# A change to a kernel

A Trainium2 kernel in raw Bass. Each change is traced through the code before it is run; then its result is given, and at the end why.

## The inputs

From the reference program:

~~~python
D_MODEL = 1024
BATCH = 1
SEQ = 512
DEPTH = 1
N_META = 16
BLOCK = 128
PAD = BLOCK - N_META
CHUNK = 64
HG_HEADS = D_MODEL // 128
HG_DK = 128
HG_DV = 128
HG_KDIM = HG_HEADS * HG_DK
HG_WIDTH = HG_HEADS * HG_DV
DA_HEADS = D_MODEL // 128
DA_D = 64
DA_WIDTH = DA_HEADS * 2 * DA_D
ROPE_DIM = DA_D // 4
ROPE_THETA = 500000.0
EPS = 1e-6
PROJ_SIZES = (HG_KDIM, HG_KDIM, HG_WIDTH, HG_WIDTH,
              DA_WIDTH, DA_WIDTH, DA_WIDTH, DA_WIDTH, D_MODEL, D_MODEL)
PROJ_WIDTH = sum(PROJ_SIZES)
kernel_name = "hgrn2_diffattn_gated_hybrid"
_drawn_inputs = setup_inputs
def setup_inputs(seed: int = 0) -> dict:
    key = jax.random.key(seed)
    ks = jax.random.split(key, 14)
    f32 = jnp.float32
    nrm = lambda k, shape, s: jax.random.normal(k, shape, f32) * s
    return {
        "x": nrm(ks[0], (BATCH, SEQ, D_MODEL), 1.0),
        "meta_tokens": nrm(ks[1], (N_META, D_MODEL), 1.0),
        "norm_g": 1.0 + nrm(ks[2], (DEPTH, D_MODEL), 0.02),
        "w_in": nrm(ks[3], (DEPTH, D_MODEL, PROJ_WIDTH), D_MODEL ** -0.5),
        "hg_lb_logits": nrm(ks[4], (DEPTH + 1, HG_KDIM), 0.5),
        "hg_norm_g": 1.0 + nrm(ks[5], (DEPTH, HG_DV), 0.02),
        "da_lambda": nrm(ks[6], (DEPTH, 4, DA_D), 0.1),
        "da_norm_g": 1.0 + nrm(ks[7], (DEPTH, 2 * DA_D), 0.02),
        "w_branch_a": nrm(ks[8], (DEPTH, HG_WIDTH, D_MODEL), HG_WIDTH ** -0.5),
        "w_branch_b": nrm(ks[9], (DEPTH, DA_WIDTH, D_MODEL), DA_WIDTH ** -0.5),
        "w_out": nrm(ks[10], (DEPTH, D_MODEL, D_MODEL), D_MODEL ** -0.5),
        "final_g": 1.0 + nrm(ks[11], (D_MODEL,), 0.02),
    }
def setup_inputs(seed=0):
    import zlib
    import numpy as np
    out = dict(_drawn_inputs(seed))
    spreads = {}
    factors = {'norm_g': 3.44, 'hg_norm_g': 8.0, 'da_norm_g': 8.0, 'final_g': 2.827}
    for name, (base, spread) in spreads.items():
        noise = np.random.default_rng([zlib.crc32(name.encode()), seed]).standard_normal(out[name].shape)
        drawn = base * np.exp(spread * noise) if base else spread * noise
        out[name] = __import__('jax').numpy.asarray(drawn.astype(out[name].dtype))
    for name, factor in factors.items():
        out[name] = (out[name] * factor).astype(out[name].dtype)
    return out
~~~

## The kernel

This version passes the check below. Parts that the changes do not touch are left out, as marked.

~~~python
import numpy as np
import concourse.bass as bass
from concourse import mybir
F32 = mybir.dt.float32
F32R = mybir.dt.float32r
BF16 = mybir.dt.bfloat16
U8 = mybir.dt.uint8
ALU = mybir.AluOpType
ACT = mybir.ActivationFunctionType
AX = mybir.AxisListType
P = 128
D = 1024
# ... lines 13 to 15 left out
KT = D // P
HEADS = D // P
# ... lines 18 to 25 left out
NEG = -1e30
HUGE = 3e38
LEVELS = [1 << i for i in range(7)]
X_ORDER = (0, 1, CH, 2, 3)
HQ, HF, HI, HZ, AQ, AK, AV, AZ, GA, GB = (i * D for i in range(10))
UNIT = 1024
BLK = 512
SLOTS = 8
RAW = 2
UNITS = 4
COLS = (HI, HZ, AV, AZ)
PAIRS = ((HF, HQ), (AK, AQ))
PARTS = 7
PER_HEAD = 2 * UNITS + 2 * PARTS
# ... lines 40 to 45 stand in the diff
B0 = G0 + PARTS * GATES
ORDER = [(d, 0) for d in range(4)] + [(d, 1) for d in range(4)] + [(d, j) for d in range(4, KT) for j in range(2)]
BRANCH_UNITS = len(ORDER)
ALL_UNITS = BRANCH_UNITS + 8
Y_BANKS = ((3, 0, 1, 2), (4, 5, 6, 7))
OUT_BANKS = ((3, 4, 0, 5), (1, 6, 2, 7))
SLOTS_A_HEAD = 8 * UNITS + 4 * PARTS
# ... lines 53 to 59 stand in the diff
    q, k = np.arange(P)[:, None], np.arange(P)[None, :]
    bias = np.zeros((P, SEQ), np.float32)
    bias[:, SEQ - P:] = np.where(k <= q, np.float32(0), np.float32(NEG))
    masks = np.zeros((P, len(LEVELS), 2, 2, P // 2), np.uint8)
    s = np.arange(P)[:, None]
    j = np.arange(P // 2)[None, :]
    for i, m in enumerate(LEVELS):
        for back in range(2):
            t = (j // m) * 2 * m + m * (1 - back) + j % m
            masks[:, i, back, :, :] = ((s // (2 * m) == t // (2 * m)) & ((s // m) % 2 == back))[:, None, :]
    half = ROPE_DIM // 2
    inv = np.float32(ROPE_THETA) ** (-np.arange(half, dtype=np.float32) * np.float32(2.0) / np.float32(ROPE_DIM))
    ang = np.arange(TOK, dtype=np.float32)[None, :] * inv.astype(np.float32)[:, None]
    cos, sin = np.cos(ang), np.sin(ang)
# ... lines 74 to 79 left out
def build(nc, x, meta_tokens, norm_g, w_in, lb_logits, hg_norm_g, da_lambda, da_norm_g,
# ... lines 81 to 87 left out
    uT_hi, o = at("uT_hi", [P, KT, TOK], F32R, base)
    uT_lo, o = at("uT_lo", [P, KT, TOK], F32R, o)
    t_hi, o = at("t_hi", [P, 4, KT // 2, SEQ // 2], F32R, o)
    t_raw, _ = at("t_raw", [P, 4, KT // 2, SEQ // 2], F32, o)
    t_lo, o = at("t_lo", [P, 4, KT // 2, SEQ // 2], F32R, o)
    w_raw, o = at("w_raw", [P, RAW, UNIT], F32, o)
# ... lines 94 to 99 left out
    oa, o = at("oa", [P, KT, SEQ], F32, region_o)
    oa_lo, _ = at("oa_lo", [P, KT, SEQ], F32R, region_o)
    region_ob = o
    ob, o = at("ob", [P, KT, SEQ], F32, region_ob)
    ob_lo, _ = at("ob_lo", [P, KT, SEQ], F32R, region_ob)
# ... lines 105 to 126 left out
    on = st
# ... lines 128 to 151 left out
    w_raw2, o2 = at("w_raw2", [P, RAW, UNIT], F32, region_r)
    w_sum2, _ = at("w_sum2", [P, BLK], F32, o2)
    t_m, o2 = at("t_m", [P, 2, SEQ], F32, o2)
    oa_hi, o2 = at("oa_hi", [P, KT, SEQ], F32R, o2)
    tg, o2 = at("tg", [P, 2 * GATES, SEQ], F32, o2)
    assert o2 <= o
    m_hi, o2 = at("m_hi", [P, KT, SEQ], F32R, base)
    m_lo, o2 = at("m_lo", [P, KT, SEQ], F32R, o2)
    ob_hi, o2 = at("ob_hi", [P, KT, SEQ], F32R, base + 33792)
# ... lines 161 to 175 left out
    PAIR = ps[:, 0:2, 0:TOK // 2]
# ... lines 177 to 183 left out
    w_loaded = [sem(f"w_loaded{i}") for i in range(2 * RAW)]
# ... lines 185 to 187 left out
    sums, pair_hi, pair_lo = sem("sums"), sem("pair_hi"), sem("pair_lo")
    base_loaded = [sem(f"base_loaded{i}") for i in range(2)]
    s1_added, s3_added, adds_begun = sem("s1_added"), sem("s3_added"), sem("adds_begun")
    unit_neg, part_neg = sem("unit_neg"), sem("part_neg")
    unit_added = [sem(f"unit_added{i}") for i in range(3)]
    part_added = [sem(f"part_added{i}") for i in range(2)]
    p1_saved, p5_saved, comb, c11_taken, k_tanh, g_tanh = (sem(n) for n in ("p1_saved", "p5_saved", "comb", "c11_taken", "k_tanh", "g_tanh"))
    t1_sum, t3_sum, t_hi_ready, t_ready = sem("t1_sum"), sem("t3_sum"), sem("t_hi_ready"), sem("t_ready")
    t2_sum, t4_sum = sem("t2_sum"), sem("t4_sum")
# ... lines 197 to 211 left out
    meta_scored, scores_seen = sem("meta_scored"), sem("scores_seen")
    nb_ready, exp_done, p_ready, pT_ready = sem("nb_ready"), sem("exp_done"), sem("p_ready"), sem("pT_ready")
    y_taken, m_sum, mhi_ready, mlo_ready = (sem(n) for n in ("y_taken", "m_sum", "mhi_ready", "mlo_ready"))
    o_done, o_taken, o_sq, o_half, o_gained, o_ms, o_rstd, y_left, y_right = (sem(n) for n in (
        "o_done", "o_taken", "o_sq", "o_half", "o_gained", "o_ms", "o_rstd", "y_left", "y_right"))
    def made(h, i):
        return FIRST + PER_HEAD * h + i + 1
    def blk(a, i):
        i %= SLOTS
        return a[:, i // 2, i % 2 * BLK:(i % 2 + 1) * BLK]
    def raw_at(r):
        return w_raw[:, r, :] if r < RAW else w_raw2[:, r - RAW, :]
    def sum_at(r):
        return (w_sum if r < RAW else w_sum2)[:, :]
# ... lines 226 to 232 stand in the diff
    def unit_hi(act, r, loads, slot, free, negate=False):
        act.wait_ge(w_loaded[r], 16 * loads)
        if free is not None:
            act.wait_ge(w_used, free)
        act.activation(w_hi[:, slot, :], raw_at(r), ACT.Copy).then_inc(hi_ready, 1)
        if negate:
            act.activation(w_lo[:, slot, :], raw_at(r), ACT.Copy, scale=-1.0).then_inc(unit_neg, 1)
    def unit_lo(eng, n, r, slot, ready):
        eng.wait_ge(hi_ready, n)
        eng.tensor_tensor(w_lo[:, slot, :], raw_at(r), w_hi[:, slot, :].bitcast(F32), ALU.subtract).then_inc(ready, 1)
    def half_hi(act, half, loads, free):
        act.wait_ge(w_loaded[0], 16 * loads)
        act.wait_ge(w_used, free)
        act.activation(blk(w_hi, half), w_raw[:, 0, half * BLK:(half + 1) * BLK], ACT.Copy)             .then_inc((hi_first, hi_ready)[half], 1)
    def half_lo(dve, half, ready):
        dve.wait_ge((hi_first, hi_ready)[half], ready)
        ins = dve.tensor_tensor(blk(w_lo, half), w_raw[:, 0, half * BLK:(half + 1) * BLK], blk(w_hi, half).bitcast(F32),
                                ALU.subtract)
        if half == 1:
            ins.then_inc(lo_ready, 1)
    def part_hi(act, q, j, r, loads, i, free):
        if j in (5, 6):
            act.wait_ge(sums, 2 * q + j - 4)
        elif j == 1:
            act.wait_ge(s1_added, 16 * q + 16)
        elif j == 2:
            act.wait_ge(s3_added, 16 * q + 16)
        else:
# ... lines 261 to 267 stand in the diff
        dve.tensor_tensor(blk(w_lo, i), part_src(r, j), blk(w_hi, i).bitcast(F32), ALU.subtract).then_inc(pair_lo, 1)
# ... lines 269 to 279 stand in the diff
    def walk(t, at_e, *dims):
        return bass.AP(t.tensor, t.offset + at_e, [list(t.ap[0])] + [list(d) for d in dims])
    HALF = SEQ // 2
    def backwards(a, k):
        return walk(a[:, k, :], META + HALF + P - 1, (P, CH // 2), (-1, P))
    def first_half(t, m):
        return walk(t, 0, (HALF + m, 2), (2 * m, HALF // (2 * m)), (1, m))
    def second_half(t, m):
        return walk(t, m, (HALF - m, 2), (2 * m, HALF // (2 * m)), (1, m))
    def hg(h, step):
        return HG * (h + 1) + HG_STEPS.index(step) + 1
    def atn(h, step):
        return AT * (h + 1) + AT_STEPS.index(step) + 1
# ... lines 293 to 303 left out
    with block:
        @block.sync
        def _(sp):
            def load(r, src):
                sp.dma_start(raw_at(r), src.rearrange("u p n -> p (u n)")).then_inc(w_loaded[r], 16)
            def columns(h, col, r):
                load(r, w_in[bass.ds(h + col // P, 1), :, :])
            def base_21(h, col, r):
                sp.dma_start(sum_at(r), w_in[bass.ds(h + col // P, 1), :, 0:BLK].rearrange("u p n -> p (u n)")) \
                    .then_inc(base_loaded[r // RAW], 16)
            def units_of_head(h):
                sp.wait_ge(lo_ready, UNITS + h + 1)
                sp.sem_inc(slot_free, 1)
                columns(h, AV, 0)
                sp.wait_ge(unit_added[0], 16 * h + 16)
                sp.sem_inc(slot_free, 1)
                columns(h, AZ, 1)
            def pair_of_head(h, r, h_next, cols):
# ... lines 322 to 325 left out
                else:
                    sp.wait_ge(pair_lo, LOWS * q)
                    sp.sem_inc(slot_free, 1)
                columns(h_next, cols[0], 0)
                base_21(h_next, cols[1], 0)
                if r == 0:
                    sp.wait_ge(unit_added[2], 16 * h + 16)
                else:
                    sp.wait_ge(part_added[1], 16 * q)
                sp.sem_inc(slot_free, 1)
                columns(h_next, cols[1], 1)
            for i in range(CH):
                sp.dma_start(x_in[:, i, :], x[i * P:(i + 1) * P, :]).then_inc(x_loaded[i], 16)
                if i == 1:
                    columns(0, HF, 0)
            columns(0, HQ, 1)
# ... lines 342 to 352 left out
            columns(0, AK, 0)
            sp.wait_ge(lo_ready, 2)
            columns(0, AQ, 1)
            sp.wait_ge(lo_ready, 3)
            columns(0, HI, 0)
            sp.wait_ge(lo_ready, 4)
            columns(0, HZ, 1)
            with sp.Fori(0, HEADS - 1) as h:
                units_of_head(h)
                pair_of_head(h, 0, h + 1, PAIRS[0])
                pair_of_head(h, 1, h + 1, PAIRS[1])
                sp.wait_ge(pair_lo, LOWS * 2 * (h + 1))
                sp.sem_inc(slot_free, 1)
                columns(h + 1, HI, 0)
                sp.wait_ge(part_added[1], 32 * h + 32)
                sp.sem_inc(slot_free, 1)
                columns(h + 1, HZ, 1)
            units_of_head(HEADS - 1)
            pair_of_head(HEADS - 1, 0, 0, (GA, GB))
# ... lines 372 to 393 stand in the diff
            for half in range(2):
                for c in range(4):
                    u = BRANCH_UNITS + 4 * half + c
                    sp.wait_ge(lo_ready, UNITS + HEADS + u - 3)
                    load(u % 4, w_out[4 * half + c:4 * half + c + 1, :, :])
                if half == 0:
                    for i in range(CH):
                        sp.dma_start(x_res[:, i, :], x[i * P:(i + 1) * P, :]).then_inc(xres_loaded, 16)
            for i in range(CH):
                for half, ready in enumerate((y_left, y_right)):
                    sp.wait_ge(ready, i + 1)
                    sp.dma_start(out[i * P:(i + 1) * P, 512 * half:512 * (half + 1)],
                                 y_out[:, i, 512 * half:512 * (half + 1)]).then_inc(stored, 16)
            sp.wait_ge(stored, 16 * 2 * CH)
        @block.gpsimd
        def _(pool):
# ... lines 410 to 422 left out
            def add_s3(q, r, loads):
# ... lines 424 to 426 left out
                pool.dma_start(raw_at(r + 1)[:, 0:BLK], raw_at(r)[:, 0:BLK], accum_op=ALU.add).then_inc(s3_added, 16)
            def add_s1(q, r, loads):
                bases = q + 1
                if isinstance(q, int) and q >= 2 * HEADS:
                    bases = 2 * HEADS + (q - 2 * HEADS) // 2 + 1 if r == 0 else (q - 2 * HEADS) // 2 + 1
                pool.wait_ge(base_loaded[r // RAW], 16 * bases)
                pool.wait_ge(w_loaded[r + 1], 16 * loads)
                pool.sem_inc(adds_begun, 1)
                pool.dma_start(sum_at(r), raw_at(r + 1)[:, BLK:], accum_op=ALU.add).then_inc(s1_added, 16)
            def add_part(q, j, r, i):
                pool.wait_ge(part_neg, 2 * q + j - 2)
                pool.sem_inc(adds_begun, 1)
                pool.dma_start(blk(w_lo, i), part_src(r, j), accum_op=ALU.add).then_inc(part_added[j - 3], 16)
            def rstd_pow(n):
                pool.wait_ge(ms_ready, n)
                pool.tensor_tensor(rstd[:, 0:CH], ms[:, 0:CH], half_neg[:, 0:CH], ALU.pow).then_inc(rstd_ready, 1)
            def head(h, last):
                def low(r, j):
                    add_part(2 * h + r, j, 0, 2 * UNITS + PARTS * r + j)
                add_unit(h, 0, 1, 1)
                add_unit(h, 1, 0, 2)
                add_unit(h, 2, 1, 3)
                add_s1(2 * h, 0, UNITS * h + 5)
                add_s3(2 * h, 0, UNITS * h + 5)
                low(0, 3)
                low(0, 4)
                add_s1(2 * h + 1, 0, UNITS * h + 6)
                add_s3(2 * h + 1, 0, UNITS * h + 6)
# ... lines 455 to 472 stand in the diff
                    add_s3(q + 1, r, loads)
            for t in range(CH):
                pool.wait_ge(o_ms, t + 1)
                pool.tensor_tensor(rstd[:, t:t + 1], ms[:, t:t + 1], half_neg[:, 0:1], ALU.pow).then_inc(o_rstd, 1)
        @block.tensor
        def _(pe):
            def three(dst, w, rhs, start, stop):
                pe.matmul(dst, w[0], rhs[0], start=start, stop=False, skip_group_check=True)
                pe.matmul(dst, w[0], rhs[1], start=False, stop=False, skip_group_check=True)
                return pe.matmul(dst, w[1], rhs[0], start=False, stop=stop, skip_group_check=True)
            def turn_x(n):
                i = X_ORDER[n]
                pe.wait_ge(x_normed, n + 1)
# ... lines 486 to 489 left out
                for k in range(KT):
# ... lines 491 to 507 left out
            def section(s, slot, ks):
                for k in ks:
                    w = tuple(a[:, slot, k * P:(k + 1) * P] for a in (w_hi, w_lo))
                    if s in (0, 1, 4):
                        for b in range(2):
                            last = three(recurrent_out(s, b), w, recurrent_in(s, b, k), k == 0 and (s, b) != (1, 1),
                                         k == KT - 1)
                    elif s % 2 == 0:
                        for b in range(2):
                            rhs = tuple(a[:, k, b * (TOK // 2):(b + 1) * (TOK // 2)] for a in (uT_hi, uT_lo))
                            last = three(PAIR[:, b, :], w, rhs, k == 0, k == KT - 1)
                    else:
                        rhs = tuple(a[:, k, META:TOK] for a in (uT_hi, uT_lo))
                        last = three(bank(2), w, rhs, k == 0, k == KT - 1)
                    if k % 4 == 3:
                        last.then_inc(w_used, 1)
# ... lines 524 to 535 left out
            def part(q, j, half, i, lo_done, meta):
# ... lines 537 to 545 left out
                for k in (2 * half, 2 * half + 1):
                    if j in (0, 3):
                        dst = bank(0)[:, from_:META + HALF]
                        rhs = tuple(a[:, (0 if j == 0 else KT // 2) + k, from_:META + HALF] for a in (uT_hi, uT_lo))
                    elif j == 6:
                        dst = bank(2)[:, 0:HALF]
                        rhs = tuple(a[:, KT // 2 + k, META + HALF:TOK] for a in (uT_hi, uT_lo))
# ... lines 553 to 556 left out
                    last = three(dst, w, rhs, j in (0, 1, 2, 5) and k == 0, k == KT // 2 - 1)
                if half == 1:
                    last.then_inc(w_used, 1)
            def pair_part(h, r, step, last_head):
                q, j = 2 * h + r, step // 2
                if step == 0:
                    if r == 0:
                        pe.wait_ge(sec_taken, UNITS * h + UNITS + 3)
                    else:
                        pe.wait_ge(comb, 10 + 10 * h + 2)
                elif step == 2:
                    if r == 0:
                        pe.wait_ge(sec_taken, UNITS * h + UNITS + 4)
                    else:
# ... lines 571 to 576 stand in the diff
                pe.wait_ge(u_ready_lo, (3, NT)[half])
                for k in range(KT):
                    last = three(recurrent_out(s, half), tuple(a[:, s + 3 & 3, k * P:(k + 1) * P] for a in (w_hi, w_lo)),
                                 recurrent_in(s, half, k), k == 0, k == KT - 1)
                    if half == 1 and k % 4 == 3:
                        last.then_inc(w_used, 1)
            pe.wait_ge(ident_in, 16)
            turn_x(0)
            turn_x(1)
            pe.wait_ge(rows_ready, 48)
            pe.transpose(bank(3)[:, 256:256 + 2 * HEADS + 2], rows_in[:, :], ident[0:2 * HEADS + 2, 0:2 * HEADS + 2]) \
                .then_inc(pe_pre, 1)
            turn_x(2)
            turn_x(3)
# ... lines 591 to 595 left out
            for s in range(2, UNITS):
                pe.wait_ge(lo_ready, s + 1)
                pe.wait_ge(sec_taken, s - 1)
                section(s, s + 3 & 3, range(KT))
            def level(h, e):
# ... lines 601 to 609 left out
                if e > 2:
                    last = e - 1 if level_bank(e - 1) == level_bank(e) else e - 2
                    pe.wait_ge(lvl_taken, 7 * h + last)
# ... lines 613 to 688 left out
                for j in range(b + 1):
                    pe.transpose(bank(B_T)[:, j * P:(j + 1) * P], p[:, META + j * P:META + (j + 1) * P],
                                 ident[:, :])
                dst = bank(B_T if b < CH - 1 else B_A)[0:META, 3 * P:]
                pe.transpose(dst, p[:, 0:META], ident[:, :]).then_inc(at_done, 1)
            def attend(h, b):
                pe.wait_ge(pT_ready, 4 * h + b + 1)
                dst = bank(B_A)[:, b * P:(b + 1) * P]
                for j in range(b + 1):
                    pe.matmul(dst, pT[:, j, :], v_b[:, j, :], start=(j == 0), stop=False)
                pe.matmul(dst, pT[:, CH, :], v_b[:, CH, :], start=False, stop=True) \
                    .then_inc(at_done, 1)
            def head(h, last):
                for t in range(SLOTS_A_HEAD):
# ... lines 703 to 710 stand in the diff
                            level(h, e)
                    for b in range(2):
                        if t == AT_AT[f"s{b}"]:
                            scores(h, b)
                    if t == HG_AT["keys"]:
                        keys_token_major(h)
                    if t == AT_AT["values"]:
                        pe.wait_ge(sec_taken, UNITS * h + UNITS + 3)
                        pe.wait_ge(og_ready, 2 * h + 2)
                        values_token_major(vT_b, B_T, at_done)
                    if t == HG_AT["values"]:
                        pe.wait_ge(ktok_ready, h + 1)
                        values_token_major(vT_a, B_HG, hg_done)
                    if t == HG_AT["sums"]:
                        state_sums(h)
                    if t == HG_AT["out"]:
                        outputs(h)
                    if t == HG_AT["turn"]:
# ... lines 729 to 741 left out
            for n in range(GATES):
                q = 2 * HEADS + n
                for j in range(PARTS):
                    if j < 3:
                        pe.wait_ge(comb, 10 + 5 * q - (3, 0, 2)[j])
                    for half in range(2):
                        part(q, j, half, 6 + PARTS * n + j, low_done(q, j), False)
            branches = (oa_hi, oa_lo), (ob_hi, ob_lo)
            pe.wait_ge(oalo_ready, 4)
            for u, (d, j) in enumerate(ORDER):
# ... lines 752 to 760 left out
                for k in range(KT):
                    w = tuple(a[:, u % 4, k * P:(k + 1) * P] for a in (w_hi, w_lo))
                    last = three(bank(Y_BANKS[j][d % 4]), w, tuple(a[:, k, :] for a in branches[j]), k == 0, k == KT - 1)
                last.then_inc(w_used, 2)
            pe.wait_ge(y_taken, 2 * KT - 4)
            def project(j, c, t):
                for k in range(2):
                    mt = tuple(a[:, 2 * c + k, t * P:(t + 1) * P] for a in (m_hi, m_lo))
                    ws = tuple(a[:, c, 512 * k:512 * (k + 1)] for a in (w_hi, w_lo))
                    last = three(bank(OUT_BANKS[j][t]), mt, ws, c == 0 and k == 0, c == 3 and k == 1)
                return last
            for c in range(4):
                pe.wait_ge(lo_ready, UNITS + HEADS + BRANCH_UNITS + c + 1)
                pe.wait_ge(mlo_ready, 2 * c + 2)
                for t in range(CH):
                    last = project(0, c, t)
                    if c == 3 and t < CH - 1:
                        last.then_inc(o_done, 1)
                last.then_inc(w_used, 2)
            pe.wait_ge(y_taken, 2 * KT)
            for t in range(CH):
                for c in range(4):
                    if t == 0:
                        pe.wait_ge(lo_ready, UNITS + HEADS + BRANCH_UNITS + 4 + c + 1)
                    last = project(1, c, t)
                last.then_inc(o_done, 1)
        @block.scalar
        def _(act):
# ... lines 789 to 805 left out
            def turned_x(n):
                i = X_ORDER[n]
                act.wait_ge(x_turned, n + 1)
                if i == CH:
                    act.activation(uT_hi[:, :, 0:META], bank(3)[:, 0:KT * META].rearrange("p (k t) -> p k t", k=KT),
# ... lines 811 to 857 left out
            def take(h, s):
                act.wait_ge(w_used, made(h, 2 * (s - 4) + 1))
                if s == 4:
                    act.wait_ge(hg_done, hg(h - 1, "values"))
                    act.activation(vT_a[:, 0:META], ps[:, 0, 0:META], ACT.Copy)
                    act.activation(pair(vT_a[:, META:]), ps[:, 0:2, META:META + HALF], ACT.Copy).then_inc(sec_taken, 1)
                elif s == 6:
                    act.wait_ge(at_done, atn(h - 1, "t0"))
                    act.activation(pair(vT_b[:, :]), PAIR, ACT.Copy).then_inc(sec_taken, 1)
                else:
                    act.wait_ge(gate_ready, 2 * h + (2 if s == 5 else 3))
                    act.activation(th_z[:, :], bank(2), ACT.Tanh, scale=0.5)
                    gate, gain = (gate_a, gain_a) if s == 5 else (gate_b, gain_b)
                    act.activation(gate[:, :], bank(2), ACT.Copy, scale=gain).then_inc(sec_taken, 1)
            def t_high(i, sum_, n):
                act.wait_ge(sum_, n)
                act.activation(t_hi[:, i, :, :], t_raw[:, i, :, :], ACT.Copy).then_inc(t_hi_ready, 1)
# ... lines 875 to 879 left out
            t_high(0, t1_sum, 3)
            first_take(2)
            unit_hi(act, 1, 3, 1, 6, True)
            t_high(1, t2_sum, 2)
# ... lines 884 to 900 left out
            def square(h, branch, b, done, step):
                act.wait_ge(done, step)
# ... lines 903 to 918 left out
            def values_out(h, b, v, done, step, ready):
                act.wait_ge(done, step)
# ... lines 921 to 924 left out
            def part_of_head(h, r, j):
                part_hi(act, 2 * h + r, j, 0, UNITS * h + 5 + r, 2 * UNITS + PARTS * r + j, made(h, PARTS * r + j))
            def head(h, last):
                def c_11(r):
                    act.wait_ge(w_used, made(h, 2 * UNITS + PARTS * r + 3))
                    if last:
                        gate_11(r, 2 * h + r, made(h, 2 * UNITS + PARTS * r + 3))
                    elif r == 0:
                        act.wait_ge(hg_done, hg(h, "keys"))
                        act.activation(kk[:, 0:META + HALF], bank(0)[:, 0:META + HALF], ACT.Tanh, scale=0.5) \
                            .then_inc(c11_taken, 1)
                    else:
                        act.wait_ge(at_done, atn(h, "s3"))
                        act.activation(kT[:, 0:META + HALF], bank(0)[:, 0:META + HALF], ACT.Copy) \
                            .then_inc(c11_taken, 1)
                def p_1(r):
                    save_p1(2 * h + r, made(h, 2 * UNITS + PARTS * r))
                def p_5(r):
                    save_p5(2 * h + r, made(h, 2 * UNITS + PARTS * r + 1))
                def parts(r, *js):
# ... lines 945 to 950 stand in the diff
                parts(0, 0, 3)
# ... lines 952 to 961 stand in the diff
                               ACT.Copy)
# ... lines 963 to 969 stand in the diff
                take(h, 7)
                probs_out(h, 0)
                p_1(0)
                p_5(0)
                exps(h, 2)
                square(h, 0, B_HG, hg_done, hg(h, "out"))
                probs_out(h, 1)
                c_11(0)
                parts(1, 0, 3, 1, 2)
                probs_out(h, 2)
                parts(1, 4, 5)
                exps(h, 3)
                if last:
                    gate_rest(0, 2 * h)
                else:
                    act.wait_ge(comb, 10 + 10 * h + 5)
                    act.activation(kk[:, META + HALF:], kk[:, META + HALF:], ACT.Tanh, scale=0.5).then_inc(k_tanh, 1)
                p_1(1)
                p_5(1)
                parts(1, 6)
                probs_out(h, 3)
# ... lines 991 to 997 stand in the diff
                    unit_hi(act, 1, UNITS * h + 7, 1, made(h, 19), True)
            def gate_hi(n, *js):
                r = n % 2 * RAW
                loads = 35 + n // 2 if r == 0 else 1 + n // 2
                for j in js:
                    part_hi(act, 2 * HEADS + n, j, r, loads, 6 + PARTS * n + j, G0 + PARTS * n + j + 1 - SLOTS)
            head(0, False)
# ... lines 1005 to 1011 stand in the diff
                unit_hi(act, raw, loads, u % 4, B0 + 2 * u + 2 - SLOTS)
            def split_hi(branch, e):
                hi, full = ((oa_hi, oa), (ob_hi, ob))[branch]
                act.activation(hi[:, 2 * e:2 * e + 2, :], full[:, 2 * e:2 * e + 2, :], ACT.Copy).then_inc(oahi_ready, 1)
            act.wait_ge(og_ready, 2 * HEADS + 2)
            gate_rest(1, 2 * HEADS - 1)
            for n in range(GATES):
                q, at_n = 2 * HEADS + n, G0 + PARTS * n
                gate_hi(n, 6)
                save_p1(q, at_n + 1)
                save_p5(q, at_n + 2)
                if n + 1 < GATES:
                    gate_hi(n + 1, 0)
# ... lines 1025 to 1028 left out
                if n + 1 < GATES:
                    gate_hi(n + 1, 3)
                gate_11(n + 2, q, at_n + 4)
                if n + 1 < GATES:
                    gate_hi(n + 1, 1, 2, 4, 5)
# ... lines 1034 to 1036 left out
            gate_rest(KT - 1, 2 * HEADS + GATES - 1)
# ... lines 1038 to 1066 left out
        def _(dve):
# ... lines 1068 to 1086 left out
            def turned_x(n):
                i = X_ORDER[n]
                dve.wait_ge(u_ready_hi, n + 1)
                if i == CH:
                    dve.tensor_tensor(uT_lo[:, :, 0:META], bank(3)[:, 0:KT * META].rearrange("p (k t) -> p k t", k=KT),
# ... lines 1092 to 1147 left out
            k_1, k_2 = slice(0, KT // 2), slice(KT // 2, KT)
# ... lines 1149 to 1191 left out
            def t_low(i, n):
                dve.wait_ge(t_hi_ready, n)
                dve.tensor_tensor(t_lo[:, i, :, :], t_raw[:, i, :, :], t_hi[:, i, :, :].bitcast(F32),
                                  ALU.subtract).then_inc(t_ready, 1)
            t_low(0, 1)
            def t4_hi():
                dve.wait_ge(t2_sum, 2)
                dve.tensor_tensor(t4, uT_hi[:, k_2, half_1].bitcast(F32), t2, ALU.subtract).then_inc(t4_sum, 1)
            def t4_lo():
                dve.wait_ge(t4_sum, 1)
                dve.tensor_tensor(t4, t4, uT_lo[:, k_2, half_1].bitcast(F32), ALU.add).then_inc(t4_sum, 1)
            def t3_hi():
                dve.tensor_tensor(t3, uT_hi[:, k_1, half_2].bitcast(F32), uT_hi[:, k_2, half_2].bitcast(F32),
                                  ALU.subtract).then_inc(t3_sum, 1)
            def t3_add():
                dve.wait_ge(t3_sum, 1)
                dve.tensor_tensor(t3, t3, uT_lo[:, k_1, half_2].bitcast(F32), ALU.add).then_inc(t3_sum, 1)
# ... lines 1209 to 1214 stand in the diff
                dve.tensor_tensor(p75[:, :], bank(1)[:, 0:HALF], p75[:, :], ALU.subtract).then_inc(comb, 1)
            def comb_16(q, used):
                dve.wait_ge(w_used, used)
                dve.wait_ge(p1_saved, q + 1)
                dve.tensor_tensor(p16[:, :], bank(0)[:, 0:HALF], p16[:, :], ALU.subtract).then_inc(comb, 1)
            def comb_21(q, dst):
                dve.wait_ge(comb, 10 + 5 * q + 2)
                add_halves(dst, bank(1)[:, 0:HALF], ALU.add)
            def comb_22(q, dst):
                add_halves(dst, p75[:, :], ALU.add)
            def comb_12(q, used, dst):
                dve.wait_ge(w_used, used)
                add_halves(dst, bank(2)[:, 0:HALF], ALU.subtract)
            def add_halves(dst, left, op):
                right = p16[:, :]
# ... lines 1230 to 1235 stand in the diff
                    dve.wait_ge(dve_own, OWN * (h + 1) + count[0])
                def mark(ins):
                    count[0] += 1
                    ins.then_inc(dve_own, 1)
                def chain(ins):
                    mark(ins)
                    chained()
                def used(r, j):
                    return made(h, 2 * UNITS + PARTS * r + j)
                def sum_75(r):
                    comb_75(2 * h + r, used(r, 2))
                def sum_16(r):
                    comb_16(2 * h + r, used(r, 5))
                def out_21(r):
                    if last:
# ... lines 1251 to 1256 left out
                def out_22(r):
                    if last:
# ... lines 1259 to 1262 left out
                def out_12(r):
                    if last:
# ... lines 1265 to 1276 left out
                def next_level(m):
                    chained()
                    if m > 1:
                        dve.wait_ge(lvl_taken, 7 * h + LEVELS.index(m))
# ... lines 1281 to 1375 left out
                def probs(b):
                    n = n_keys(b)
                    p1, p2 = e1[:, b % 2, 0:n], e2[:, b % 2, 0:n]
                    dve.wait_ge(exp_done, 8 * h + 2 * b + 2)
                    chain(dve.reciprocal(r_2, l_2[:, b:b + 1]))
                    chain(dve.scalar_tensor_tensor(c_2, l_1[:, b:b + 1], neg_lam, r_2, ALU.mult, ALU.mult))
                    dve.scalar_tensor_tensor(p1, p2, c_2, p1, ALU.mult, ALU.add).then_inc(p_ready, 1)
                def low(r, *js):
                    for j in js:
                        part_lo(dve, 2 * h + r, j, 0, 2 * UNITS + PARTS * r + j)
                dve.wait_ge(c11_taken, 2 * h + 2)
                dve.wait_ge(comb, 10 * h + 10)
                chained()
                dve.tensor_tensor(kk[:, 0:META - 1], kk[:, 0:META - 1], to_end[:, 0:META - 1], ALU.mult)
                swap_pairs(kT[:, :])
                def early(*steps):
# ... lines 1392 to 1425 stand in the diff
                dve.wait_ge(hg_done, hg(h, "sums"))
                chain(dve.tensor_copy(st[:, 0, :], bank(B_HG)[:, 0:P]))
                for c in range(CH - 1):
                    ins = dve.scalar_tensor_tensor(st[:, c + 1, :], st[:, c, :], t_of[128][:, c:c + 1],
                                                   bank(B_HG)[:, (c + 1) * P:(c + 2) * P], ALU.mult, ALU.add)
                    if c < CH - 2:
                        chain(ins)
# ... lines 1433 to 1438 stand in the diff
                low(1, 0)
                norm(0, B_HG)
                gate(1)
                gated(0)
                low(1, 1, 2)
                sum_2(dve, 2 * h + 1, 0)
                sum_16(0)
                out_21(0)
                out_22(0)
# ... lines 1448 to 1466 stand in the diff
                gated(1)
                out_12(1)
# ... lines 1469 to 1484 stand in the diff
            def split_lo(branch, e):
                lo, full, hi = ((oa_lo, oa, oa_hi), (ob_lo, ob, ob_hi))[branch]
                two = slice(2 * e, 2 * e + 2)
                dve.wait_ge(oahi_ready, 4 * branch + e + 1)
                dve.tensor_tensor(lo[:, two, :], full[:, two, :], hi[:, two, :].bitcast(F32), ALU.subtract) \
                    .then_inc(oalo_ready, 1)
            for n in range(GATES):
                q, at_n = 2 * HEADS + n, G0 + PARTS * n
                g_a, g_b = gates_at(n + 2)
                more = n + 1 < GATES
# ... lines 1495 to 1506 stand in the diff
                comb_21(q, g_b[:, 0:HALF])
                comb_22(q, g_b[:, HALF:])
                if more:
                    gate_low(n + 1, 5)
                else:
                    branch_lo(1)
                comb_12(q, at_n + 7, g_a[:, HALF:])
                if more:
                    sum_4(dve, q + 1, (n + 1) % 2 * RAW)
            branch_lo(2)
            branch_lo(3)
            for e in range(4):
                split_lo(1, e)
            def merge(d):
# ... lines 1521 to 1523 left out
                for b in range(2):
                    if b == 1:
                        dve.wait_ge(w_used, B0 + 2 * ORDER.index((d, 1)) + 2)
                    else:
                        dve.wait_ge(w_used, B0 + 2 * ORDER.index((d, 0)) + 2)
# ... lines 1529 to 1576 left out
def kernel(**inputs):
# ... lines 1578 to 1582 left out
    for n in ("w_in", "w_branch_a", "w_branch_b"):
        w = laid[n].reshape(KT, P, -1, P)
# ... lines 1585 to 1594 left out
~~~

## The check

Each version is built for the chip and then run in the instruction-level simulator with its race detector on. The run must end, and the outputs must be finite and agree with the reference within bounds. A version can fail by a data race, a semaphore race, a deadlock, NaN or inf, wrong values, a read of memory that it has not written, or a refusal by the build. The simulator fills memory that was never written with NaN and refuses most reads of bytes that still belong to an earlier tile.

## Change 1, to the kernel above

~~~diff
--- before.py
+++ after.py
@@ -40,6 +40,7 @@
 HI_ORDER = (0, 3, 1, 2, 4, 5, 6)
 BY_VECTOR = (0, 1, 2, 5, 6)
 LOWS = len(BY_VECTOR)
+GATE_LOWS = (0, 3, 1, 2, 4, 5, 6)
 FIRST = 2 * UNITS
 GATES = KT - 2
 G0 = FIRST + PER_HEAD * HEADS
@@ -53,7 +54,7 @@
 HG_STEPS = ["l1", "l2", "l4", "l8", "l16", "l32", "l64", "keys", "values", "sums", "out", "turn"]
 AT_STEPS = ["s0", "s1", "values", "t0", "s2", "a0", "t1", "a1", "t2", "s3", "a2", "t3", "a3", "turn"]
 HG, AT = len(HG_STEPS), len(AT_STEPS)
-HG_AT = dict(zip(HG_STEPS, (2, 7, 10, 13, 16, 19, 22, 25, 30, 33, 36, 42)))
+HG_AT = dict(zip(HG_STEPS, (2, 7, 11, 14, 17, 20, 23, 26, 30, 33, 36, 42)))
 AT_AT = dict(zip(AT_STEPS, (21, 21, 30, 33, 33, 36, 37, 40, 42, 44, 46, 51, 53, 59)))
 def constants():
     ident = np.eye(P, dtype=np.float32)
@@ -226,7 +227,13 @@
     def part_src(r, j):
         return (raw_at(r)[:, 0:BLK], sum_at(r), raw_at(r + 1)[:, 0:BLK], raw_at(r)[:, BLK:],
                 raw_at(r + 1)[:, BLK:], raw_at(r)[:, 0:BLK], raw_at(r)[:, BLK:])[j]
+    def of_gates(q):
+        return isinstance(q, int) and q >= 2 * HEADS
+    def lows_before(q):
+        return LOWS * 2 * HEADS + PARTS * (q - 2 * HEADS) if of_gates(q) else LOWS * q
     def low_done(q, j):
+        if of_gates(q):
+            return pair_lo, lows_before(q) + GATE_LOWS.index(j) + 1
         if j not in BY_VECTOR:
             return part_added[j - 3], 16 * q + 16
         return pair_lo, LOWS * q + BY_VECTOR.index(j) + 1
@@ -261,7 +268,7 @@
             act.wait_ge(w_loaded[r + 1 if j == 4 else r], 16 * loads)
         act.wait_ge(w_used, free)
         act.activation(blk(w_hi, i), part_src(r, j), ACT.Copy).then_inc(pair_hi, 1)
-        if j not in BY_VECTOR:
+        if j not in BY_VECTOR and not of_gates(q):
             act.activation(blk(w_lo, i), part_src(r, j), ACT.Copy, scale=-1.0).then_inc(part_neg, 1)
     def part_lo(dve, q, j, r, i):
         dve.wait_ge(pair_hi, PARTS * q + HI_ORDER.index(j) + 1)
@@ -269,11 +276,11 @@
     def sum_2(dve, q, r):
         dve.wait_ge(s1_added, 16 * q + 16)
         dve.wait_ge(s3_added, 16 * q + 16)
-        dve.wait_ge(pair_lo, LOWS * q + 1)
+        dve.wait_ge(*low_done(q, 0))
         a_11 = raw_at(r)[:, 0:BLK]
         dve.tensor_tensor(a_11, sum_at(r), a_11, ALU.add).then_inc(sums, 1)
     def sum_4(dve, q, r):
-        dve.wait_ge(part_added[0], 16 * q + 16)
+        dve.wait_ge(*low_done(q, 3))
         dve.wait_ge(sums, 2 * q + 1)
         a_12 = raw_at(r)[:, BLK:]
         dve.tensor_tensor(a_12, raw_at(r)[:, 0:BLK], a_12, ALU.add).then_inc(sums, 1)
@@ -372,22 +379,28 @@
             pair_of_head(HEADS - 1, 1, 1, (GA, GB))
             for n in range(GATES):
                 q, r = 2 * HEADS + n, n % 2 * RAW
+                if n == 0:
+                    sp.wait_ge(pair_lo, LOWS * (q - 1) + 3)
+                    sp.wait_ge(sums, 2 * q - 1)
+                    base_21(n + 2, GB, r)
+                    sp.wait_ge(part_added[1], 16 * q)
+                    columns(n + 2, GB, r + 1)
+                    sp.wait_ge(pair_lo, LOWS * q)
+                    columns(n + 2, GA, r)
+                    continue
                 if n == 1:
                     sp.wait_ge(og_ready, 2 * HEADS + 1)
                 else:
-                    before = q if n == 0 else q - 1
-                    sp.wait_ge(pair_lo, LOWS * before)
-                    sp.wait_ge(part_added[1], 16 * before)
+                    sp.wait_ge(pair_lo, lows_before(q - 1))
+                base_21(n + 2, GB, r)
+                columns(n + 2, GB, r + 1)
                 columns(n + 2, GA, r)
-                columns(n + 2, GB, r + 1)
-                base_21(n + 2, GB, r)
             sp.dma_start(g_fin[:, :], final_g.rearrange("(a n) -> a n", a=1).to_broadcast([P, D])) \
                 .then_inc(xres_loaded, 16)
             for u, (d, j) in enumerate(ORDER):
                 if u < 4:
                     q = 2 * HEADS + GATES - 2 + u // 2
-                    sp.wait_ge(pair_lo, LOWS * (q + 1))
-                    sp.wait_ge(part_added[1], 16 * (q + 1))
+                    sp.wait_ge(pair_lo, lows_before(q + 1))
                 else:
                     sp.wait_ge(lo_ready, UNITS + HEADS + u - 3)
                 load(u % 4, (w_branch_a, w_branch_b)[j][d:d + 1, :, :])
@@ -455,18 +468,18 @@
                 rstd_pow(2 * h + 1)
                 low(1, 3)
                 low(1, 4)
+                rstd_pow(2 * h + 2)
                 if last:
                     add_s1(2 * HEADS, 0, 35)
                     add_s3(2 * HEADS, 0, 35)
-                rstd_pow(2 * h + 2)
             with pool.Fori(0, HEADS - 1) as h:
                 head(h, False)
             head(HEADS - 1, True)
             for n in range(GATES):
-                q, r, i = 2 * HEADS + n, n % 2 * RAW, 6 + PARTS * n
-                add_part(q, 3, r, i + 3)
-                add_part(q, 4, r, i + 4)
+                q = 2 * HEADS + n
                 if n + 1 < GATES:
+                    pool.wait_ge(s1_added, 16 * q + 16)
+                    pool.wait_ge(s3_added, 16 * q + 16)
                     r = (n + 1) % 2 * RAW
                     loads = 35 + (n + 1) // 2 if r == 0 else 1 + n // 2
                     add_s1(q + 1, r, loads)
@@ -571,6 +584,8 @@
                         pe.wait_ge(comb, 10 + 10 * h + 5)
                 elif step == 4 and r == 1:
                     pe.wait_ge(comb, 10 + 10 * h + 3)
+                if r == 0 and step in (2, 4, 8, 10):
+                    pe.wait_ge(t_ready, (2, 4, 8, 10).index(step) + 1)
                 part(q, j, step % 2, 2 * UNITS + PARTS * r + j, low_done(q, j), not last_head)
             def half_section(s, half):
                 pe.wait_ge(lo_ready, s + 1)
@@ -703,8 +718,6 @@
                     if t < UNITS * KT:
                         unit(h, t // KT, t % KT)
                     else:
-                        if t == UNITS * KT:
-                            pe.wait_ge(t_ready, 4)
                         pair_part(h, (t - UNITS * KT) // (2 * PARTS), (t - UNITS * KT) % (2 * PARTS), last)
                     for e in range(1, 8):
                         if t == HG_AT[HG_STEPS[e - 1]]:
@@ -945,6 +958,8 @@
                     for j in js:
                         part_of_head(h, r, j)
                 unit_hi(act, 0, UNITS * h + 4, 2, made(h - 1, 21), True)
+                if isinstance(h, int) and h == 0:
+                    t_high(3, t4_sum, 2)
                 rotated_hi(h, 0)
                 take(h, 4)
                 unit_hi(act, 1, UNITS * h + 4, 3, made(h - 1, 15), True)
@@ -952,10 +967,7 @@
                 take(h, 5)
                 rotated_hi(h, 1)
                 if isinstance(h, int) and h == 0:
-                    t_high(3, t4_sum, 2)
                     t_high(2, t3_sum, 3)
-                parts(0, 1, 2)
-                take(h, 6)
                 exps(h, 0)
                 act.wait_ge(hg_done, hg(h, "keys"))
                 act.activation(k_tok[:, 0:CH - 1, :].rearrange("p c d -> p (c d)"), bank(B_HG)[:, 0:(CH - 1) * P],
@@ -963,7 +975,9 @@
                 act.activation(k_tok[0:META, CH - 1, :], bank(B_HG)[0:META, (CH - 1) * P:], ACT.Copy) \
                     .then_inc(ktok_ready, 1)
                 exps(h, 1)
-                parts(0, 4, 5)
+                parts(0, 1)
+                take(h, 6)
+                parts(0, 2, 4, 5)
                 values_out(h, B_T, v_b, at_done, atn(h, "values"), vb_ready)
                 values_out(h, B_HG, v_a, hg_done, hg(h, "values"), va_ready)
                 parts(0, 6)
@@ -991,7 +1005,7 @@
                 square(h, 1, B_A, at_done, atn(h, "a3"))
                 c_11(1)
                 if last:
-                    gate_hi(0, 0)
+                    gate_hi(0, 0, 3)
                 else:
                     half_hi(act, 0, UNITS * h + 7, made(h, 16))
                     half_hi(act, 1, UNITS * h + 7, made(h, 17))
@@ -1005,7 +1019,7 @@
             with act.Fori(0, HEADS - 2) as i:
                 head(i + 1, False)
             head(HEADS - 1, True)
-            gate_hi(0, 3, 1, 2, 4, 5)
+            gate_hi(0, 1, 2, 4, 5)
             def branch_hi(u):
                 raw = u % 4
                 loads = (38 if raw < RAW else 4) + u // 4
@@ -1209,6 +1223,8 @@
             def t3_take():
                 dve.wait_ge(t3_sum, 2)
                 dve.tensor_tensor(t3, t3, uT_lo[:, k_2, half_2].bitcast(F32), ALU.subtract).then_inc(t3_sum, 1)
+            t4_hi()
+            t4_lo()
             def comb_75(q, used):
                 dve.wait_ge(w_used, used)
                 dve.wait_ge(p5_saved, q + 1)
@@ -1230,6 +1246,9 @@
                 if len(dst.shape) == 3:
                     left, right = (t.rearrange("p (c t) -> p c t", t=P) for t in (left, right))
                 dve.tensor_tensor(dst, left, right, op).then_inc(comb, 1)
+            def gate_low(n, *js):
+                for j in js:
+                    part_lo(dve, 2 * HEADS + n, j, n % 2 * RAW, 6 + PARTS * n + j)
             def head(h, last):
                 count = [0]
                 def chained():
@@ -1392,34 +1411,33 @@
                     if isinstance(h, int) and h == 0:
                         for step in steps:
                             step()
+                early(t3_hi)
                 step_level(1)
                 turn_pairs(kT[:, :], 0)
                 add_pairs(kT[:, :]).then_inc(rotated, 1)
                 step_level(2)
-                early(t4_hi)
                 rotated_lo(0)
                 swap_pairs(qT[:, :])
                 step_level(3)
-                early(t4_lo)
+                early(t3_add)
                 turn_pairs(qT[:, :], META)
                 step_level(4)
-                early(t3_hi)
                 add_pairs(qT[:, :]).then_inc(rotated, 1)
                 step_level(5)
-                early(t3_add)
+                early(t3_take)
                 rotated_lo(1).then_inc(rope_ready, 1)
                 low(0, 0)
                 step_level(6)
-                early(t3_take)
                 step_level(7)
                 masked(0)
                 masked(1)
-                early(lambda: t_low(1, 2), lambda: t_low(3, 3), lambda: t_low(2, 4))
+                early(lambda: t_low(2, 4))
+                probs(0)
+                probs(1)
                 low(0, 1, 2)
                 sum_2(dve, 2 * h, 0)
-                probs(0)
-                probs(1)
                 gate(0)
+                early(lambda: t_low(3, 3))
                 low(0, 5)
                 sum_4(dve, 2 * h, 0)
                 low(0, 6)
@@ -1433,6 +1451,7 @@
                     else:
                         ins.then_inc(st_ready, 1)
                 masked(2)
+                early(lambda: t_low(1, 2))
                 sum_75(0)
                 norm_sum(0)
                 probs(2)
@@ -1448,19 +1467,21 @@
                 masked(3)
                 out_12(0)
                 low(1, 5)
+                sum_4(dve, 2 * h + 1, 0)
                 probs(3)
-                sum_4(dve, 2 * h + 1, 0)
                 low(1, 6)
                 sum_75(1)
-                if last:
-                    gate_low(0, 0)
-                else:
+                if not last:
                     opening(h + 1, mark, chain)
                 norm_sum(1)
                 if not last:
                     half_lo(dve, 0, h + 1)
                     half_lo(dve, 1, UNITS * h + UNITS + 5)
+                if last:
+                    gate_low(0, 0)
                 norm(1, B_A)
+                if last:
+                    gate_low(0, 3)
                 sum_16(1)
                 out_21(1)
                 out_22(1)
@@ -1469,16 +1490,13 @@
                 assert count[0] <= OWN, count
                 if count[0] < OWN:
                     dve.sem_inc(dve_own, OWN - count[0])
-            def gate_low(n, *js):
-                for j in js:
-                    part_lo(dve, 2 * HEADS + n, j, n % 2 * RAW, 6 + PARTS * n + j)
             head(0, False)
             with dve.Fori(0, HEADS - 2) as i:
                 head(i + 1, False)
             head(HEADS - 1, True)
             gate_low(0, 1, 2)
             sum_2(dve, 2 * HEADS, 0)
-            gate_low(0, 5)
+            gate_low(0, 4, 5)
             sum_4(dve, 2 * HEADS, 0)
             def branch_lo(u):
                 unit_lo(dve, UNITS + UNITS * HEADS + u + 1, u % 4, u % 4, lo_ready)
@@ -1495,12 +1513,13 @@
                 gate_low(n, 6)
                 comb_75(q, at_n + 3)
                 if more:
-                    gate_low(n + 1, 0)
+                    gate_low(n + 1, 0, 3)
                 if n < 4:
                     split_lo(0, n)
                 if more:
                     gate_low(n + 1, 1, 2)
                     sum_2(dve, q + 1, (n + 1) % 2 * RAW)
+                    gate_low(n + 1, 4)
                 else:
                     branch_lo(0)
                 comb_16(q, at_n + 6)
~~~

### Trace

1. The hunks in order.
 - `GATE_LOWS` is added. HG_AT moves l4 to keys one slot later.
 - `of_gates`, `lows_before`, `low_done`: gate pairs (q ≥ 16) count seven `pair_lo` each.
 - `part_hi` drops the negated copy for gates; `sum_2`/`sum_4` wait through `low_done`.
 - SP: new waits and load order for gates (w_raw, w_sum, w_raw2, w_sum2).
 - Pool: `rstd_pow` moves up; gate `add_part` calls are replaced by waits on `s1_added`/`s3_added`.
 - PE: the single `t_ready` wait is split in four.
 - ACT: `t_high(3)`, `parts`, `take(h, 6)` and `gate_hi(0, 3)` move.
 - DVE: T sums, `t_low`, `probs`, `sum_4` and gate lows move.

2. Does any HG_AT move cross a section? Sections run t=0-7, 8-15, 16-23, 24-31. l4 10→11 and l8 13→14 stay in the second; 16→17, 19→20, 22→23 stay in the third; keys 25→26 stays in the fourth. Scores at 21 still fall between l32 (20) and l64 (23), and values remain at 30. PE program order against neighbouring steps is kept.

3. Gate `pair_lo` numbering. Heads give 5·16 = 80. DVE then issues gate 0 as 0 and 3 in the last head, 1, 2, 4, 5 after it, and 6 in the loop. Later gates go 0,3 / 1,2 / 4 / 5 / 6. That is `GATE_LOWS` exactly, so q=16, j=3 is 82 and q=17, j=0 is 88. `low(1, 6)` comes before `gate_low(0, 0)`, so no head increment mixes in. ACT order matches HI_ORDER: 0,3 then 1,2,4,5, then 6.

4. Who writes w_lo for gate j=3,4? `part_lo` on DVE, slot 6+7n+j mod 8, after `pair_hi`, which ACT raises after `w_used`. For n=0, j=3 the slot is 1, last used by q=15, j=2 (15+2=17); the free value G0+3+1-8 = G0-4 is the count after that part. PE reads it after `pair_lo` 82. SBUF subtract on DVE is legal, as the other parts show.

5. Are raw halves overwritten too soon? `sum_2` writes a_11 after j=0's low and both adds. `sum_4` writes a_12 after low 3, whose `pair_hi` wait follows ACT's read. Low 4 uses the r+1 tile, untouched by either sum. Low 6 needs high 6, which waits for sums 2q+2, so it reads the finished sum.

6. SP, n=0, q=16. `base_21` overwrites w_sum after `pair_lo` 78 (lows 0,1,2 of q=15) and sums 31, which is `sum_2` of q=15. On DVE low 1 and `sum_2` are the readers, and ACT's j=1, which reads it too, comes before low 1; the accumulating DMA into it finished before ACT's j=1. Next w_raw[1] is loaded after `part_added[1]` 256, the last read of its right half; its left half was finished at low 2. Then w_raw[0] waits for 80, after `sum_4` and low 6. Each load has its own semaphore, and prior counts have landed.

7. SP, later n. n=2 (q=18) waits `lows_before(17)` = 87: all of q=16, the previous owner of r=0. Its adds were observed before lows 1,2. n=5 (q=21) waits `lows_before(20)` = 108, all q=19. Branch u=0 waits 115 (q=20 finished), u=2 waits 122 (q=21 finished); DVE ends at 80+42 = 122. n=1 keeps the `og_ready` wait that guards region_r.

8. Does removing `add_part` let two adds share a semaphore? Pool waits `s1_added` and `s3_added` at 16q+16 before issuing q+1, so one is in flight on each. For q=16 itself, `low(1, 4)` waited `part_neg` 32, given by ACT after j=1,2 of q=15, which had waited both. The Trainium skill warns that two in-flight DMAs on one semaphore can satisfy each other's wait; this order excludes that. No printed gate wait uses `adds_begun`.

9. T order. DVE now does `t_low` 0, 2, 3, 1, so `t_ready` 1,2,3,4 means T1, T3, T4, T2. PE waits 1 at step 2 (j=1), 2 at step 4 (j=2), 3 at step 8 (j=4), 4 at step 10 (j=5). The rhs lines for these j are left out, but the sums shown are Winograd's: S1·T1, S3·T3, A22·T4, S2·T2, with j=6 using the plain second-half block. The order agrees. ACT makes high 0, 1, 3, 2; the waits `t_low(3, 3)`, `t_low(2, 4)`, `t_low(1, 2)` agree.

10. t_lo aliases t_raw: is T2 raw destroyed before T4 needs it? `t4_hi` runs in the preamble, long before `t_low(1, 2)`. `t4_lo` waits `t4_sum` 1 first. The skill says DVE same-engine reads need a semaphore; the T sums carry theirs, and `t2_sum` 2 follows the earlier writes of uT_lo on the same in-order queue.

11. Deadlock in a head? PE at t=30 waits for `take(h, 6)`. ACT before it needs keys (t=26), masked scores (t=21) and `parts(0, 1)`, whose slot frees at t=7 and whose add is issued by Pool without PE. DVE reaches masked(1) from levels at t≤23. So `take(h, 6)` arrives. At t=34 PE waits `take(h, 7)`, after ACT's `parts(0, 6)`; that needs `sum_4`, after low 5 and gate(0). Parts 2,4,5 need slots freed by t=23, and `values_out` needs t=30. DVE's `probs(1)` needs only `exps(h, 1)`. No cycle.

12. Head 0's new PE waits: t=36 needs `t_low(2, 4)`, after masked(1); ACT's `t_high(2)` needs `t3_take`, after level 5 (l16 at t=17). t=40 needs `t_low(3, 3)`, after gate(0). t=42 needs `t_low(1, 2)`, after masked(2), whose scores are issued at t=33. DVE's preceding wait is sums at t=33. All are earlier on PE.

13. Last head: `gate_low(0, 0)` stands between norm_sum(1) and norm(1). It needs ACT's `gate_hi(0, 0, 3)`, after square and c_11(1), and w_raw[0], loaded after `pair_lo` 80. None waits on norm(1). `rstd_pow` now precedes the gate adds, and its input comes from norm_sum(1), ahead on DVE. Gate loop: high 4 of n+1 needs at_n+4 and high 5 at_n+5, both PE counts reachable before comb_16 and comb_12; PE's j=1 of q+1 waits comb_12 of q, which DVE reaches first.

14. Build: `gate_low` is now defined before `head`; `h` of a Fori is not int, so `of_gates` is False there. No new buffer is allocated.

15. The riskiest new access is SP's early `base_21` into w_sum; `sp.wait_ge(sums, 2 * q - 1)` with `pair_lo` 78 closes it. The remaining uncertainty is left-out lines around the reordered steps. The forecast is that the version passes.

Verdict before the run: it passes the check (chance of passing: 80 in 100).

### Result

The version passed the check.

## Why change 1 passed

A near version failed with a semaphore race:

~~~text
SemaphoreRace: Activation (I-3724) waits for semaphore $125 s1_added >= 272, which can be met by Pool (I-504) (incremented it to 272) and also by Pool (I-512) (incremented it to 288): on hardware the wait may pass after either.
~~~

From that version to this one:

~~~diff
--- before.py
+++ after.py
@@ -479,4 +479,6 @@
                 q = 2 * HEADS + n
                 if n + 1 < GATES:
+                    pool.wait_ge(s1_added, 16 * q + 16)
+                    pool.wait_ge(s3_added, 16 * q + 16)
                     r = (n + 1) % 2 * RAW
                     loads = 35 + (n + 1) // 2 if r == 0 else 1 + n // 2
~~~

The place most likely to break is the Pool gate loop. The change removes `add_part(q, 3, r, i + 3)` and `add_part(q, 4, r, i + 4)`, and with them their waits on `part_neg`. ACT raised `part_neg` for j=4 (not for j=3, which comes earlier in `HI_ORDER`) only after its j=1 and j=2 waits on `s1_added` and `s3_added`, so those waits also held Pool back from the adds of q+1.

What holds it now is `pool.wait_ge(s1_added, 16 * q + 16)` and the same wait on `s3_added`. For q=16 both wait for 16·17 = 272, so the add of q=17, which carries `s1_added` to 288, is issued only after the add of q=16 has counted in full.

The near version lacks exactly these two lines. Its message names the pair: ACT's wait for 272 could be met by Pool I-504 (to 272) or by I-512 (to 288). The waits left inside `add_s1` for q=17 concern `base_loaded[1]` and `w_loaded[3]`, which say nothing about the add of q=16. The same gap for `s3_added` is likely; the message does not name it.

The rule comes from the message. The Trainium skill's DMA page agrees: two DMAs in flight on one semaphore can fill a wait before the first has landed. The near version on a chip: not run.

The trace in hindsight. Step 8 decided it: it asked whether two adds could share a semaphore and closed that with the two lines whose absence the near version shows to be a race. Step 15 ranked `base_21` into w_sum as riskier, but the near run broke elsewhere.

Step 11 has two false phrases. "whose add is issued by Pool without PE": `add_s1` waits for a load that SP issues after `unit_added[2]`, which goes back to `unit_hi` waiting for `w_used` at `made(h - 1, 15)`, an earlier PE count. "needs only `exps(h, 1)`": `probs` also waits on `dve_own` through `chain`, which DVE raises itself. Neither changes the outcome.

Steps 9 to 12 rest partly on left-out lines (part operands, level bodies, `add_unit`). The simulator pass settles their order and deadlock doubts there only.

To carry over. When a change removes accumulating DMAs whose waits also spaced out later DMAs on a shared semaphore, check that the next one is still ordered after the earlier full count, or after every wait for that count.
